# A change to a kernel

A Trainium2 kernel in Tile. Each change is traced through the code before it is run; then its result is given, and at the end why.

## The inputs

From the reference program:

~~~python
D_MODEL = 1024
BATCH = 1
SEQ = 512
DEPTH = 2
DEC_BATCH = 8
DEC_SEQ = 16
PAST_LEN = 256
CHUNK = 64
N_PREV_CHUNKS = 8
WINDOW = N_PREV_CHUNKS * CHUNK
BAND = (N_PREV_CHUNKS + 1) * CHUNK
N_HEADS = 8
HEAD_DIM = 64
ATTN_W = N_HEADS * HEAD_DIM
CONV_W = 512
CONV_K = 3
REL_CLIP = 128
N_REL = 2 * REL_CLIP + 1
D_FF = 2816
EPS = 1e-6
NEG_INF = -1e30
IN_COLS = 3 * CONV_W + 3 * ATTN_W + 2 * D_MODEL
kernel_name = "hybrid_shortconv_chunkband_macaron_step"
_drawn_inputs = setup_inputs
def setup_inputs(seed: int = 0) -> dict:
    key = jax.random.key(seed)
    ks = jax.random.split(key, 24)
    f32 = jnp.float32
    kv_rows = min(WINDOW, PAST_LEN)
    def nrm(k, shape, scale):
        return jax.random.normal(k, shape, f32) * scale
    def gain(k, shape):
        return 1.0 + 0.02 * jax.random.normal(k, shape, f32)
    return {
        "x_prompt": nrm(ks[0], (BATCH, SEQ, D_MODEL), 1.0),
        "x_sample": nrm(ks[1], (DEC_BATCH, DEC_SEQ, D_MODEL), 1.0),
        "cache_k": nrm(ks[2], (DEPTH, DEC_BATCH, kv_rows, N_HEADS, HEAD_DIM), 1.0),
        "cache_v": nrm(ks[3], (DEPTH, DEC_BATCH, kv_rows, N_HEADS, HEAD_DIM), 1.0),
        "state_conv": nrm(ks[4], (DEPTH, DEC_BATCH, CONV_K - 1, CONV_W), 1.0),
        "norm_ffn1": gain(ks[5], (DEPTH, D_MODEL)),
        "w_ffn1_gu": nrm(ks[6], (DEPTH, D_MODEL, 2 * D_FF), D_MODEL ** -0.5),
        "w_ffn1_down": nrm(ks[7], (DEPTH, D_FF, D_MODEL), D_FF ** -0.5),
        "norm_mix": gain(ks[8], (DEPTH, D_MODEL)),
        "w_in": nrm(ks[9], (DEPTH, D_MODEL, IN_COLS), D_MODEL ** -0.5),
        "b_gate": nrm(ks[10], (DEPTH, 2 * D_MODEL), 0.02),
        "w_conv": nrm(ks[11], (DEPTH, CONV_K, CONV_W), CONV_K ** -0.5),
        "rel_bias": nrm(ks[12], (DEPTH, N_HEADS, N_REL), 0.1),
        "w_conv_out": nrm(ks[13], (DEPTH, CONV_W, D_MODEL), CONV_W ** -0.5),
        "w_attn_out": nrm(ks[14], (DEPTH, ATTN_W, D_MODEL), ATTN_W ** -0.5),
        "w_o": nrm(ks[15], (DEPTH, D_MODEL, D_MODEL), D_MODEL ** -0.5),
        "norm_ffn2": gain(ks[16], (DEPTH, D_MODEL)),
        "w_ffn2_gu": nrm(ks[17], (DEPTH, D_MODEL, 2 * D_FF), D_MODEL ** -0.5),
        "w_ffn2_down": nrm(ks[18], (DEPTH, D_FF, D_MODEL), D_FF ** -0.5),
        "norm_final": gain(ks[19], (D_MODEL,)),
    }
def setup_inputs(seed=0):
    import zlib
    import numpy as np
    out = dict(_drawn_inputs(seed))
    spreads = {}
    factors = {'norm_ffn1': 3.304,
     'b_gate': 29.241,
     'rel_bias': 20.466,
     'norm_ffn2': 5.412,
     'norm_final': 8.049}
    for name, (base, spread) in spreads.items():
        noise = np.random.default_rng([zlib.crc32(name.encode()), seed]).standard_normal(out[name].shape)
        drawn = base * np.exp(spread * noise) if base else spread * noise
        out[name] = __import__('jax').numpy.asarray(drawn.astype(out[name].dtype))
    for name, factor in factors.items():
        out[name] = (out[name] * factor).astype(out[name].dtype)
    return out
~~~

## The kernel

This version passes the check below. Parts that the changes do not touch are left out, as marked.

~~~python
from contextlib import ExitStack
import numpy as np
import concourse.bass as bass
import concourse.tile as tile
from concourse import mybir
from concourse._compat import with_exitstack
from concourse.masks import make_identity
F32 = mybir.dt.float32
F32R = mybir.dt.float32r
AF = mybir.ActivationFunctionType
ALU = mybir.AluOpType
PSUM = bass.MemoryType.PSUM
P = 128
D = 1024
L = 2
SEQ = 512
NB = 8
TS = 16
T = SEQ + NB * TS
HT = T // 2
PAST = 256
H = 8
HD = 64
AW = H * HD
CW = 512
FF = 2816
KT = D // P
FT = FF // P
FH = FT // 2
CT = CW // P
CHUNK = 64
CLIP = 128
CH = 1024
EPS = 1e-6
NEG = -1e30
USEG = 2 + TS
NP = KT // 2
NT = T // P
GP = 4
FFNS = {"a0": ((4, 2, 4, 4, 4, 4), 4), "b0": ((2, 4, 4, 4, 8), 0),
        "a1": ((2, 4, 4, 4, 4, 4), 0), "b1": ((2, 4, 4, 4, 5, 3), 0)}
PARTS = slice(0, 3 * P), slice(3 * P, T)
XT4, XN6, XT7, X21, X22, X11, XT5 = range(7)
UW = 2 + SEQ + NB * USEG
O_G1, O_GM, O_G2, O_GF = 0, L * KT, 2 * L * KT, 3 * L * KT
O_BG = O_GF + KT
O_WC = O_BG + L * 2 * KT
O_ST = O_WC + L * 3 * CT
NSM = O_ST + L * CT * NB * 2
# ... lines 50 to 63 left out
def mixer_order():
    out = [("g", m) for m in range(GP)] + [("co", m) for m in range(GP)]
    for b, name in enumerate(("co", "ao")):
        for m in range(0 if b else GP, KT, 2):
            out += [("gu", b * KT + m), (name, m), (name, m + 1)]
    return out + [("o", m) for m in range(KT)]
def kinds():
    out = []
    def plain(n):
        out.extend([8] * (n // 8) + [n % 8] * (n % 8 > 0))
# ... lines 74 to 91 left out
        for what, _ in mixer_order():
# ... lines 93 to 101 left out
def two(ps):
    return ps[:, :, :HT]
def halves(t):
    return t.rearrange("p (a b) -> p a b", a=2)
@with_exitstack
def trunk(ctx: ExitStack, tc: tile.TileContext, xin, wst, small, pbias, samplebias, kcache, vcache,
          yout, ko, vo, co):
    nc = tc.nc
    PE, DVE, ACT, POOL, SP = nc.tensor, nc.vector, nc.scalar, nc.gpsimd, nc.sync
    cp = ctx.enter_context(tc.tile_pool(name="cp", bufs=1))
    xp = ctx.enter_context(tc.tile_pool(name="xp", bufs=1))
    hp = ctx.enter_context(tc.tile_pool(name="hp", bufs=KT))
    wp = ctx.enter_context(tc.tile_pool(name="wp", bufs=3))
    tp = ctx.enter_context(tc.tile_pool(name="tp", bufs=4))
    sp = ctx.enter_context(tc.tile_pool(name="sp", bufs=2))
    ps2 = ctx.enter_context(tc.tile_pool(name="ps2", bufs=2, space=PSUM))
    ps1 = ctx.enter_context(tc.tile_pool(name="ps1", bufs=4, space=PSUM))
    ORDERED = {mybir.EngineType.PE, mybir.EngineType.DVE, mybir.EngineType.Activation}
    def acc(name):
        return ps2.tile([P, 2, 512], F32, tag="acc", name=name)
    def att(name):
        return ps1.tile([P, 512], F32, tag="att", name=name)
    def tmp(name):
        return tp.tile([P, UW], F32, tag="t", name=name)[:, :T]
    def split(hi, lo, src):
        ACT.copy(hi, src)
        DVE.tensor_tensor(out=lo, in0=src, in1=hi.bitcast(F32), op=ALU.subtract)
# ... lines 129 to 137 left out
    raws, ready = [], []
    sums, pool = {}, [None]
    def load(i):
        while len(raws) <= i:
            n = len(raws)
            raw = wp.tile([P, CH], F32, tag="raw", name=f"raw{n}", bufs=3)
            raws.append(raw)
            SP.dma_start(raw, wst[n])
        return raws[i]
    def add(out, a, b):
        DVE.tensor_tensor(out=out, in0=a, in1=b, op=ALU.add)
# ... lines 149 to 151 left out
    def source(i):
        if i >= len(slabs):
            return None
        if i not in sources:
# ... lines 156 to 161 left out
            else:
                rb = load(n + 1)
                if arg == 1 and kind == "gu":
                    st = sums[n] = pool[0].tile([P, CH], F32, tag="s65", name=f"s65_{n}", bufs=1)
# ... lines 166 to 168 left out
                elif arg == 1:
                    flush()
                    st = sums[n] = att(f"s6_{n}")
                    add(ra[:, h1], ra[:, h1], rb[:, h1])
                    add(st, ra[:, h1], rb[:, h2])
                    add(rb[:, h1], rb[:, h1], rb[:, h2])
                    sources[i] = [(st, h1), (rb, h1)]
                elif arg == 2:
                    if kind == "gu":
                        add(ra[:, h1], ra[:, h1], rb[:, h1])
                    add(ra[:, h2], sums.pop(n)[:, h1], ra[:, h2])
                    sources[i] = [(ra, whole)]
                else:
# ... lines 182 to 184 left out
    def prep(i):
# ... lines 186 to 189 left out
        hi = wp.tile([P, CH], F32R, tag="whi", name=f"whi{i}", bufs=3)
        lo = wp.tile([P, CH], F32R, tag="wlo", name=f"wlo{i}", bufs=3)
# ... lines 192 to 198 left out
    def flush():
        for lo, src, hi in pending:
            DVE.tensor_tensor(out=lo, in0=src, in1=hi.bitcast(F32), op=ALU.subtract)
        pending.clear()
    used = [0]
    def slab(hold=False):
        flush()
        i = used[0]
        used[0] += 1
        while len(ready) < min(i + 2, len(slabs)):
            prep(len(ready))
            flush()
        prep(i + 2)
        if not hold:
            flush()
        return ready[i], slabs[i]
    def ahead():
        source(len(ready))
    def begin():
        prep(used[0] + 2)
    def quiet():
        used[0] += 1
        return ready[used[0] - 1]
    def chunk():
        return slab()[0]
    hold = [False]
    class Tiles:
        def __init__(self):
            self.cur = None
            self.at = self.n = 0
        def take(self):
            if self.at == self.n:
                self.cur, (kind, _, width) = slab(hold[0])
                assert kind == "plain"
                self.at, self.n = 0, width // P
            j = self.at
            self.at += 1
            return tuple(c[:, j * P : (j + 1) * P] for c in self.cur)
    tiles = Tiles()
    def steps(ps, ops, at=()):
        n = len(ops)
        for k, (xh, xl) in enumerate(ops):
            if k in at:
                at[k]()
            wh, wl = tiles.take()
            for j, (w, x) in enumerate(((wh, xh), (wh, xl), (wl, xh))):
                for a in range(2):
                    PE.matmul(ps[:, a, :HT], w, x[:, a * HT : (a + 1) * HT],
                              start=k == 0 and j == 0, stop=k == n - 1 and j == 2)
            if k < n - 1:
                yield
    def product(ps, ops, at=()):
        for _ in steps(ps, ops, at):
            pass
    def block(ps, s, half, ops, ks, start, stop):
        for kp in ks:
            w = [z[:, (half * NP + kp) * P : (half * NP + kp + 1) * P] for z in s]
            xh, xl = ops(kp)
            for j, (a, b) in enumerate(((w[0], xh), (w[0], xl), (w[1], xh))):
                PE.matmul(ps, a, b, start=start and kp == 0 and j == 0,
                          stop=stop and kp == NP - 1 and j == 2, skip_group_check=True)
    sm = cp.tile([P, NSM], F32, name="sm")
    ACT.dma_start(sm, small)
    ident = cp.tile([P, P], F32, name="ident")
    make_identity(nc, ident)
    ones = cp.tile([P, P], F32, name="ones")
    POOL.memset(ones, 1.0)
    epst = cp.tile([P, 1], F32, name="epst")
    POOL.memset(epst, EPS)
    early = cp.tile([P, 1], F32, name="early")
    less = cp.tile([P, L * KT], F32, name="less")
    POOL.tensor_scalar(out=less, in0=sm[:, O_GM : O_GM + L * KT], scalar1=-1.0, scalar2=None, op0=ALU.mult)
    x = [xp.tile([P, T], F32, name=f"x{k}") for k in range(KT)]
    for k in range(KT):
        SP.dma_start(x[k], xin[:, k, :])
        if k == 0:
            raws.append(wp.tile([P, CH], F32, tag="raw", name="raw0", bufs=3))
        if k % 2 == 0:
            c = slice(k * P, (k + 2) * P)
            SP.dma_start(raws[0][:, c], wst[0][:, c])
    def norm(name, goff, ssum):
        out = []
        for k in range(KT):
            g = sm[:, goff + k : goff + k + 1]
            hi = hp.tile([P, T], F32R, tag="hhi", name=f"hhi{name}_{k}")
            lo = hp.tile([P, T], F32R, tag="hlo", name=f"hlo{name}_{k}")
            ACT.activation(hi, x[k], AF.Copy, scale=g)
            DVE.scalar_tensor_tensor(out=lo, in0=x[k], scalar=g, in1=hi.bitcast(F32),
                                     op0=ALU.mult, op1=ALU.subtract)
            out.append((hi, lo))
        for k in range(KT):
            if k == 0:
                ACT.activation(ssum, x[k], AF.Square)
            else:
                sq = tmp(f"sq{name}_{k}")
                ACT.activation(sq, x[k], AF.Square)
                DVE.tensor_tensor(out=ssum, in0=ssum, in1=sq, op=ALU.add)
        st = Stats(name)
        st.caps = sp.tile([P, T], F32, tag="rr", name=f"caps{name}", bufs=2)
        st.rr = sp.tile([P, T], F32, tag="rr", name=f"rr{name}", bufs=2)
        def stats():
            st.sums([ssum], att(f"nps{name}"))
            st.roots()
            st.turn(ssum, st.r)
            for a in range(2):
                c = slice(a * HT, (a + 1) * HT)
                ps = att(f"nbc{name}_{a}")[:, :HT]
                PE.matmul(ps, ones, ssum[:, c], start=True, stop=True)
                ACT.copy(st.rr[:, c], ps)
        return out, st, stats
    class Stats:
        def __init__(self, name):
            self.name = name
            self.s = sp.tile([P, NT], F32, tag="nrms", name=f"nrms{name}", bufs=3)
            self.r = sp.tile([P, NT], F32, tag="ninv", name=f"ninv{name}", bufs=2)
        def sums(self, parts, ps):
            self.ps = ps
            for c in range(NT):
                for i, z in enumerate(parts):
                    PE.matmul(ps[:, c : c + 1], z[:, c * P : (c + 1) * P], ones[:, 0:1],
                              start=i == 0, stop=i == len(parts) - 1)
        def roots(self):
            ACT.activation(self.s, self.ps[:, :NT], AF.Sqrt, bias=epst[:, 0:1], scale=1.0 / D)
            DVE.reciprocal(self.r, self.s)
        def turn(self, out, r):
            n = out.shape[1] // P
            DVE.tensor_tensor(out=out.rearrange("p (c t) -> p c t", c=n),
                              in0=ident.unsqueeze(1).to_broadcast([P, n, P]),
                              in1=r.unsqueeze(2).to_broadcast([P, n, P]), op=ALU.mult)
    def scaled(out, ps, rr):
        DVE.tensor_tensor(out=halves(out), in0=two(ps), in1=halves(rr), op=ALU.mult)
    class Expand(Stats):
        def __init__(self, fp, name, goff, prev):
            super().__init__(name)
            self.fp, self.goff, self.prev = fp, goff, prev
            self.ssum = fp.tile([P, T], F32, tag="ssum", name=f"ssum{name}", bufs=1)
            self.rho = fp.tile([P, T], F32, tag="rho", name=f"rho{name}", bufs=1)
            self.ops, self.late = [], []
            self.sq = self.rest = self.rr = None
            self.known = False
        def final(self, m, square=True):
            kp, odd = divmod(m, 2)
            n = f"{self.name}_{kp}"
            if not odd:
                self.E = self.fp.tile([P, 3, HT], F32, name=f"xe{n}", tag="even", bufs=1)
                hi = self.fp.tile([P, 7, HT], F32R, name=f"xhi{n}", tag=f"xhi{kp}")
                lo = self.fp.tile([P, 7, HT], F32R, name=f"xlo{n}", tag=f"xlo{kp}")
                self.ops.append((hi, lo))
            else:
                O = self.fp.tile([P, 5, HT], F32, name=f"xo{n}", tag="odd", bufs=1)
            E = self.E
            hi, lo = self.ops[kp]
            end = m == KT - 1
            if square:
                self.square(m)
            g = sm[:, self.goff + m : self.goff + m + 1]
            B = O[:, 3:5] if odd else E[:, 0:3:2]
# ... lines 356 to 374 left out
                def rest():
                    ACT.copy(hi[:, 0:3], O[:, 0:3])
                    self.late.append((lo[:, 0:3], O[:, 0:3], hi[:, 0:3]))
                    if end:
                        self.flush()
# ... lines 380 to 386 left out
        def flush(self):
            for lo, src, hi in self.late:
                DVE.tensor_tensor(out=lo, in0=src, in1=hi.bitcast(F32), op=ALU.subtract)
            self.late.clear()
        def weights(self, m):
            if m == KT - 3:
                source(used[0] + 3)
            elif m == KT - 1:
                self.flush()
                ahead()
                flush()
                begin()
        def square(self, m):
            if m == 0:
                ACT.activation(self.ssum, x[0], AF.Square)
            else:
                self.sq = tmp(f"sq{self.name}_{m}")
                ACT.activation(self.sq, x[m], AF.Square)
        def add(self):
            if self.sq is not None:
                add(self.ssum, self.ssum, self.sq)
            self.sq = None
        def total(self, ps):
            self.sums([self.ssum], ps)
        def root(self):
            ACT.activation(self.s, self.ps[:, :NT], AF.Sqrt, bias=epst[:, 0:1], scale=1.0 / D)
        def diagonal(self):
            DVE.reciprocal(self.r, self.s)
            if self.prev is not None:
                DVE.tensor_tensor(out=self.r, in0=self.r, in1=self.prev.s, op=ALU.mult)
            self.turn(self.ssum, self.r)
        def spread(self, ps):
            for a in range(2):
                c = slice(a * HT, (a + 1) * HT)
                PE.matmul(ps[a], ones, self.ssum[:, c], start=True, stop=True)
            for a in range(2):
                ACT.copy(self.rho[:, a * HT : (a + 1) * HT], ps[a])
            ACT.activation(early, epst, AF.Silu)
            self.known = True
        def inverse(self):
            self.rr = sp.tile([P, T], F32, tag="rr", name=f"rr{self.name}", bufs=2)
            DVE.tensor_tensor(out=self.rr, in0=self.rho, in1=self.prev.rr, op=ALU.mult)
    def opening(fp, name, goff, n, put, tails):
# ... lines 430 to 432 left out
        whi, wlo = (wp.tile([P, CH], F32R, tag=f"w{t}", name=f"w{t}0", bufs=3) for t in ("hi", "lo"))
        ready.append((whi, wlo))
        for k in range(KT):
            g = sm[:, goff + k : goff + k + 1]
            hi = hp.tile([P, T], F32R, tag="hhi", name=f"hhi{name}_{k}")
            lo = hp.tile([P, T], F32R, tag="hlo", name=f"hlo{name}_{k}")
# ... lines 439 to 451 left out
        def out(i):
# ... lines 453 to 461 left out
            u = tmp(f"u{name}_{j}") if j > 1 else sp.tile([P, T], F32, tag="rr", name=f"u{name}_{j}", bufs=2)
# ... lines 463 to 468 left out
        def begun():
            ex.total(att(f"nps{name}"))
            ex.root()
            ex.diagonal()
        at = {2: {4: begun}, 3: {1: lambda: ex.spread([att(f"nbc{name}_{a}")[:, :HT] for a in range(2)])}}
        for i in range(2 * n):
            ps.append(acc(f"po{name}_{i}"))
            product(ps[i], h, at.get(i, {}))
            if i > 1:
# ... lines 478 to 503 left out
        def parts(j, u):
            hi = hp.tile([P, T], F32R, tag="hhi", name=f"ahi{name}_{j}")
            lo = hp.tile([P, T], F32R, tag="hlo", name=f"alo{name}_{j}")
            split(hi, lo, u)
            put(j, (hi, lo))
# ... lines 509 to 512 left out
    def gate_up(fp, n, ex, first, turned, tails, put, j):
        pa, pb, pc = (att(f"p{i}{n}")[:, :HT] for i in "abc")
        def cap(name):
            return fp.tile([P, HT], F32, tag="cap", name=f"{name}{n}", bufs=4)
        def mul(ps, s, half, x, ks, start, stop):
            block(ps, s, half, lambda kp: tuple(z[:, x] for z in ex.ops[kp]), ks, start, stop)
# ... lines 519 to 522 left out
        rho = ex.rho
        if first:
            new = not ex.known
            s0, s1 = quiet(), quiet()
# ... lines 527 to 554 left out
            def third():
                mul(pc, s2, 1, X22, every, False, True)
                add(u[:, t2], pc, u2)
            if new:
                third()
                ex.total(acc(f"nps{n}")[:, 0])
                ex.root()
                ex.diagonal()
# ... lines 563 to 566 left out
            if new:
                nbc = acc(f"nbc{n}")
                ex.spread([nbc[:, a, :HT] for a in range(2)])
            DVE.tensor_tensor(out=g[:, t2], in0=g[:, t2], in1=rho[:, t2], op=ALU.mult)
            if not new:
# ... lines 572 to 606 left out
        def tail():
            begin()
            DVE.tensor_tensor(out=g, in0=g, in1=rho, op=ALU.mult)
            DVE.tensor_tensor(out=u, in0=u, in1=g, op=ALU.mult)
            flush()
            hi = hp.tile([P, T], F32R, tag="hhi", name=f"ahi{n}")
            lo = hp.tile([P, T], F32R, tag="hlo", name=f"alo{n}")
            split(hi, lo, u)
            put(j, (hi, lo))
            ahead()
        tails.append(tail)
        if first and turned:
            tails.append(ex.inverse)
    def ffn(name, fp, ex, goff, after, end=False):
# ... lines 621 to 627 left out
        for what, a in ffn_order(name):
# ... lines 629 to 642 left out
                nxt.all([act[j] for j in js])
                break
            for m, js in a:
                pd = acc(f"pd{name}_{js[0]}_{m}")
                product(pd, [act[j] for j in js])
                done = nxt and m == KT - 1
                if nxt:
                    nxt.weights(m)
                DVE.scalar_tensor_tensor(out=halves(x[m]), in0=two(pd), scalar=0.5,
                                         in1=halves(x[m]), op0=ALU.mult, op1=ALU.add)
                if not done:
                    flush()
                if nxt:
                    nxt.final(m)
        hold[0] = False
        if not nxt:
            flush()
        return nxt
    def mixer(l, after):
        with tc.tile_pool(name=f"yp{l}", bufs=1, reuse_waits="tile") as yp:
            yas = yp.tile([P, CT, T], F32, name=f"ya{l}")
            h, st, stats = norm(f"m{l}", O_GM + l * KT, yas[:, 0, :])
            rr = st.rr
            ycs = [yp.tile([P, T], F32, name=f"yc{l}_{c}") for c in range(CT)]
            with tc.tile_pool(name=f"mp{l}", bufs=2, reuse_waits="tile") as mp:
                cn = mp.tile([P, CT, 2 * (1 + NB)], F32, name=f"cn{l}", bufs=1)
                gates = {}
                def gate(m, then=None):
                    for _ in gate_steps(m, then):
                        pass
                def gate_steps(m, then=None):
                    pg = acc(f"pgate{l}_{m}")
                    yield from steps(pg, h)
                    if then:
                        then()
                    gates[m] = tmp(f"g{l}_{m}")
                    scaled(gates[m], pg, rr)
                    sigmoid(gates[m], m)
                def sigmoid(g, m, scale=1.0):
                    bg = O_BG + l * 2 * KT + m
                    ACT.activation(g, g, AF.Sigmoid, bias=sm[:, bg : bg + 1], scale=scale)
                def others():
                    for c in range(CT):
                        yield from conv(l, c, h, rr, cn, ycs[c])
                    POOL.dma_start(co[l], cn)
                    for m in range(2):
                        yield from gate_steps(m)
                        yield
                with tc.manual_schedule(engines={mybir.EngineType.PE}):
                    attention(l, h, st, stats, mp, yas, others())
            with tc.tile_pool(name=f"gp{l}", bufs=1, reuse_waits="tile") as gp, \
                 tc.manual_schedule(engines=ORDERED):
                hold[0] = True
                mo = outputs(l, gp, h, st, ycs, yas, gate, sigmoid, gates)
        ex = after(st)
        with tc.manual_schedule(engines=ORDERED):
            hold[0] = True
            for m in range(KT):
                po = acc(f"po{l}_{m}")
                product(po, mo)
                ex.weights(m)
                DVE.tensor_tensor(out=halves(x[m]), in0=two(po), in1=halves(x[m]), op=ALU.add)
                if m < KT - 1:
                    flush()
                ex.final(m)
        return ex
    def outputs(l, gp, h, st, ycs, yas, gate, sigmoid, gates):
        rr, t1, t2 = st.rr, slice(0, HT), slice(HT, T)
        spare = [gp.tile([P, 2, T], F32, name=f"mm{l}_{i}") for i in range(2)]
        mm = ycs + [spare[i // 2][:, i % 2] for i in range(CT)]
        ts = [tuple(gp.tile([P, 4, HT], F32R, name=f"t{i}{l}_{kp}") for i in ("hi", "lo"))
              for kp in range(NP)]
        A, B = (0, 1), (2, 3)
        def operands(kp, two):
            z = spare[kp % 2].rearrange("p a (b t) -> p (a b) t", b=2)
            (xe, ge), (xo, go) = ((x[k], O_GM + l * KT + k) for k in (2 * kp, 2 * kp + 1))
            ge, no, go = sm[:, ge : ge + 1], less[:, go - O_GM : go - O_GM + 1], sm[:, go : go + 1]
            if two is A:
                ACT.activation(z[:, 3], xe[:, t2], AF.Copy, scale=ge)
            for o, a, s, b in (((1, xe[:, t1], ge, 3), (0, xo[:, t2], no, 1)) if two is A else
                               ((2, xo[:, t2], go, 3), (3, xo[:, t1], no, 0))):
                DVE.scalar_tensor_tensor(out=z[:, o], in0=a, scalar=s, in1=z[:, b],
                                         op0=ALU.mult, op1=ALU.subtract)
            c = slice(two[0], two[1] + 1)
            ACT.copy(ts[kp][0][:, c], z[:, c])
        def rest(kp, two):
            z = spare[kp % 2].rearrange("p a (b t) -> p (a b) t", b=2)
            c = slice(two[0], two[1] + 1)
            DVE.tensor_tensor(out=ts[kp][1][:, c], in0=z[:, c], in1=ts[kp][0][:, c].bitcast(F32),
                              op=ALU.subtract)
        def halves_of_h(odd, c):
            return lambda kp: tuple(z[:, c] for z in h[2 * kp + odd])
        def made(i):
            return lambda kp: tuple(z[:, i] for z in ts[kp])
        X11, X21, X22 = halves_of_h(0, t1), halves_of_h(1, t1), halves_of_h(1, t2)
# ... lines 738 to 740 left out
        def gate_pair(m, then=None):
            n = f"{l}_{m}"
            pa, pb, pc = (att(f"q{i}{n}")[:, :HT] for i in "abc")
            u, g = gates[m], gates[m + 1] = tmp(f"g{n}"), tmp(f"g{n}_1")
            c5 = gp.tile([P, HT], F32, tag="cap", name=f"c5_{n}")
# ... lines 746 to 775 left out
        def parts(pool, tag, name, src):
            hi, lo = (pool.tile([P, T], F32R, tag=f"{tag}{i}", name=f"{name}{i}") for i in ("hi", "lo"))
            split(hi, lo, src)
            return hi, lo
        def out(m, y, then=None):
            py = acc(f"py{l}_{m}")
            product(py, y)
            if then:
                then()
            g = gates[m]
            if m < KT:
                DVE.tensor_tensor(out=halves(mm[m]), in0=two(py), in1=halves(g), op=ALU.mult)
            else:
                DVE.tensor_tensor(out=halves(g), in0=two(py), in1=halves(g), op=ALU.mult)
                add(mm[m - KT], mm[m - KT], g)
            flush()
        yc, ya, mo = [], [], []
        def take(y, name, srcs):
            for c, src in enumerate(srcs):
                y.append(parts(gp, f"y{c}", f"{name}{l}_{c}", src))
        def give(ms):
            for m in ms:
                mo.append(parts(hp, "h", f"m{l}_{m}", mm[m]))
        gate(2, lambda: (flush(), take(yc, "yc", ycs), operands(0, A), operands(0, B)))
        flush()
        gate(3, lambda: (rest(0, A), rest(0, B), operands(1, A), operands(1, B)))
        rest(1, A)
        rest(1, B)
        operands(2, A)
        flush()
        out(0, yc)
        rest(2, A)
        operands(3, A)
        out(1, yc)
        rest(3, A)
        operands(2, B)
        out(2, yc)
        rest(2, B)
        operands(3, B)
        out(3, yc)
        rest(3, B)
        for m in range(GP, 2 * KT, 2):
            gate_pair(m, (lambda: take(ya, "ya", [yas[:, c, :] for c in range(CT)])) if m == KT else None)
            y = yc if m < KT else ya
            last = m == 2 * KT - 2
            out(m, y, (lambda: give(range(3))) if last else None)
            out(m + 1, y, (lambda: give(range(3, 6))) if last else None)
        give(range(6, KT))
        return mo
    def attention(l, h, norms, stats, mp, yas, others):
        rr = norms.rr
        npair = H // 2
        nt = T // P
        NQ = SEQ // P
        KS = PAST + TS
        bd = mp.tile([P, NB, npair, 2 * TS], F32, name=f"bd{l}", bufs=1)
        POOL.memset(bd, 0.0)
        ks = mp.tile([P, npair, NB * TS], F32, name=f"ks{l}", bufs=1)
        qa, ka = {}, {}
        def qproj(p):
            pq = acc(f"pq{l}_{p}")
            yield from steps(pq, h, {5: stats} if p == 0 else {})
            t = qa[p] = mp.tile([P, T], F32, name=f"q{l}_{p}", tag="q")
            DVE.scalar_tensor_tensor(out=halves(t), in0=two(pq), scalar=HD ** -0.5,
                                     in1=halves(rr), op0=ALU.mult, op1=ALU.mult)
            for e in range(2):
                r = slice(e * HD, (e + 1) * HD)
                POOL.tensor_copy(bd[r, :, p, e * TS : (e + 1) * TS],
                                 t[r, SEQ:].rearrange("p (b t) -> p b t", b=NB))
            yield
        def kproj(p):
            pk = acc(f"pk{l}_{p}")
            yield from steps(pk, h)
            t = ka[p] = mp.tile([P, T], F32, name=f"k{l}_{p}", tag="k")
            scaled(t, pk, rr)
            POOL.dma_start(ko[l, :, p, :], t)
            POOL.tensor_copy(ks[:, p, :], t[:, SEQ:])
            yield
        def work():
            for p in range(1, npair):
                yield from qproj(p)
                yield from kproj(p)
            yield from others
        def fill(n):
            for _ in range(n):
                next(stream, None)
        for _ in qproj(0):
            pass
        for _ in kproj(0):
            pass
        stream = work()
        rc = norms.r
        pv2 = [acc(f"pv{l}_{i}") for i in range(2)]
        pv = [pv2[t // 2][:, t % 2, :] for t in range(4)] + [att(f"pv{l}_4")]
        for c in range(KT // 2):
            wh, wl = chunk()
            for kk in range(2):
                xh, xl = h[2 * c + kk]
                for t in range(nt):
                    for j, (w, xx) in enumerate(((wh, xh), (wh, xl), (wl, xh))):
                        PE.matmul(pv[t], xx[:, t * P : (t + 1) * P],
                                  w[:, kk * AW : (kk + 1) * AW],
                                  start=c == 0 and kk == 0 and j == 0,
                                  stop=c == KT // 2 - 1 and kk == 1 and j == 2)
        vs = []
        for t in range(nt):
            vt = mp.tile([P, AW], F32, name=f"v{l}_{t}", bufs=1)
            ACT.activation(vt, pv[t], AF.Copy, scale=rc[:, t : t + 1])
            POOL.dma_start(vo[l, t], vt)
            vs.append(vt)
        vnew = vs[NQ]
        offs = [sum(P * (i + 1) for i in range(n)) for n in range(NQ)]
        weights = {}
        def scores(p):
            heads = [2 * p + e for e in range(2)]
            bias, ss, st = [], [], []
            for hh in heads:
                n = f"{l}_{hh}"
                bias.append(mp.tile([P, SEQ], F32, name=f"bias{n}", tag="bias"))
                POOL.dma_start(bias[-1], pbias[l, hh])
                POOL.memset(bias[-1][0:CHUNK, SEQ - CHUNK :], NEG)
                ss.append(mp.tile([P, offs[-1] + SEQ], F32, name=f"s{n}", tag="s"))
                st.append(mp.tile([P, 4, NQ], F32, name=f"st{n}", tag="st"))
            for i in (0, NQ - 1, *range(1, NQ - 1)):
                w = (i + 1) * P
                if i == NQ - 1:
                    both = acc(f"pss{l}_{p}")
                    pss = [both[:, e, :w] for e in range(2)]
                else:
                    pss = [att(f"pss{l}_{hh}_{i}")[:, :w] for hh in heads]
                for e in range(2):
                    r = slice(e * HD, (e + 1) * HD)
                    PE.matmul(pss[e], qa[p][r, i * P : (i + 1) * P], ka[p][r, :w], start=True, stop=True)
                for e in range(2):
                    DVE.tensor_tensor_reduce(
                        out=ss[e][:, offs[i] : offs[i] + w], in0=pss[e], in1=bias[e][:, SEQ - w :],
                        scale=1.0, scalar=NEG, op0=ALU.add, op1=ALU.max, accum_out=st[e][:, 0, i : i + 1])
            for e, hh in enumerate(heads):
                weigh(hh, ss[e], st[e])
        def weigh(hh, s, st):
            softmax(s, st, [(offs[i], (i + 1) * P) for i in range(NQ)])
            weights[hh] = s
        def values(p):
            pt = [mp.tile([P, offs[-1] + SEQ], F32, name=f"pt{l}_{2 * p + e}", tag="pt") for e in range(2)]
            at = [sum(P * (NQ - i) for i in range(j)) for j in range(NQ)]
            def turn(j, e):
                w = (NQ - j) * P
                s = weights[2 * p + e]
                ptp = att(f"ptp{l}_{2 * p + e}_{j}")[:, :w]
                for i in range(j, NQ):
                    PE.transpose(ptp[:, (i - j) * P : (i - j + 1) * P],
                                 s[:, offs[i] + j * P : offs[i] + (j + 1) * P], ident)
                (ACT.copy if e else DVE.tensor_copy)(pt[e][:, at[j] : at[j] + w], ptp)
            for j in range(NQ):
                for e in range(2):
                    turn(j, e)
                if j % 2:
                    yield
            py = att(f"py{l}_{p}")
            for j in range(NQ):
                for e in range(2):
# ... lines 937 to 939 left out
            ACT.copy(yas[:, p, 0:SEQ], py)
            yield
        fill(4)
        for p in range(npair):
            scores(p)
            fill(12)
            vals = values(p)
            next(vals)
            fill(2)
            next(vals)
            fill(2)
            next(vals)
        sbias = mp.tile([P, KS], F32, name=f"sbias{l}", bufs=1)
        POOL.dma_start(sbias, samplebias[l])
        G = 4
        held, ptx = {}, [None]
        def sscores(b):
            n = f"{l}_{b}"
            kc = mp.tile([P, npair * KS], F32, name=f"kc{n}", tag="kc")
            kc = kc.rearrange("p (a k) -> p a k", a=npair)
            SP.dma_start(kc[:, :, :PAST], kcache[l, b])
            vraw = mp.tile([P, offs[-1] + SEQ], F32, name=f"vc{n}", tag="s")
            vraw = vraw[:, : 2 * AW].rearrange("p (a k) -> p a k", a=2)
            SP.dma_start(vraw, vcache[l, b])
            rows = slice(b * TS, (b + 1) * TS)
            vn = mp.tile([TS, AW], F32, name=f"vn{n}", tag="vn")
            SP.dma_start(vn, vnew[rows])
            POOL.tensor_copy(kc[:, :, PAST:], ks[:, :, rows])
            pss = att(f"spss{n}")[:, :KS]
            for p in range(npair):
                PE.matmul(pss[32 * p : 32 * p + 32], bd[:, b, p, :], kc[:, p, :],
                          start=True, stop=True)
            s = mp.tile([P, KS], F32, name=f"ss{n}", tag="ss")
            st = mp.tile([P, 4, NQ], F32, name=f"sst{n}", tag="st")
            DVE.tensor_tensor_reduce(out=s, in0=pss, in1=sbias, scale=1.0, scalar=NEG,
                                     op0=ALU.add, op1=ALU.max, accum_out=st[:, 0, 0:1])
            softmax(s, st, [(0, KS)], False)
            held[b] = s, st, vraw, vn
        def svalues(b):
            n = f"{l}_{b}"
            s, st, vraw, vn = held[b]
            ptp = att(f"sptp{n}")
            for j in range(2):
                PE.transpose(ptp[:, j * P : (j + 1) * P], s[:, j * P : (j + 1) * P], ident)
            PE.transpose(ptp[:TS, 2 * P : 3 * P], s[:, PAST:], ident)
            pt = mp.tile([P, 2, P], F32, name=f"spt{n}", tag="spt")
            pn = mp.tile([TS, P], F32, name=f"spn{n}", tag="spn")
            ACT.copy(pt, ptp[:, : 2 * P].rearrange("p (a b) -> p a b", a=2))
            DVE.tensor_copy(pn, ptp[:TS, 2 * P : 3 * P])
            yield
            pys = att(f"spy{n}")[:, :P]
            for j, (w, v) in enumerate(((pn, vn), (pt[:, 0], vraw[:, 0]), (pt[:, 1], vraw[:, 1]))):
                for p in range(npair):
                    r = slice(32 * p, 32 * p + 32)
                    PE.matmul(pys[r], w[:, r], v[:, p * P : (p + 1) * P], start=j == 0, stop=j == 2)
            yx = mp.tile([P, P], F32, name=f"yx{n}", tag="yx")
            ACT.activation(yx, pys, AF.Copy, scale=st[:, 3, 0:1])
            yield
            if b % G == 0:
                ptx[0] = att(f"ptx{n}")
            PE.transpose(ptx[0][:, (b % G) * P : (b % G + 1) * P], yx, ident)
            if b % G == G - 1:
                c0 = SEQ + (b + 1 - G) * TS
                for e in range(2):
                    r = slice(e * HD, (e + 1) * HD)
                    (ACT.copy if e else DVE.tensor_copy)(
                        yas[r, :, c0 : c0 + G * TS].rearrange("p a (b t) -> p a b t", b=G),
                        ptx[0][r].rearrange("p (b a e t) -> p a b e t", b=G, a=npair, e=2)[:, :, :, e, :])
        sscores(0)
        sscores(1)
        for b in range(NB):
            vals = svalues(b)
            fill(7 + b % 2)
            next(vals)
            fill(2)
            next(vals)
            if b + 2 < NB:
                sscores(b + 2)
            fill(2)
            next(vals, None)
        fill(KT * KT)
    def softmax(s, st, parts, whole=True):
        n = len(parts)
        DVE.tensor_scalar(out=st[:, 1, :n], in0=st[:, 0, :n], scalar1=-1.0, scalar2=None, op0=ALU.mult)
        for i, (o, w) in enumerate(parts):
            ACT.activation(s[:, o : o + w], s[:, o : o + w], AF.Exp, bias=st[:, 1, i : i + 1],
                           accum_out=st[:, 2, i : i + 1])
        DVE.reciprocal(st[:, 3, :n], st[:, 2, :n])
        for i, (o, w) in enumerate(parts if whole else ()):
            DVE.tensor_scalar(out=s[:, o : o + w], in0=s[:, o : o + w], scalar1=st[:, 3, i : i + 1],
                              scalar2=None, op0=ALU.mult)
    def conv(l, c, h, rr, cn, y):
        n = f"{l}_{c}"
        pc = acc(f"pc{n}")
        yield from steps(pc, h)
        ct = tmp(f"ct{n}")
        scaled(ct, pc, rr)
        yield
        pv = acc(f"pcv{n}")
        yield from steps(pv, h)
        vt = tmp(f"vt{n}")
        scaled(vt, pv, rr)
        u = tp.tile([P, UW], F32, name=f"u{n}", tag="t")
        us = u[:, 2 + SEQ :].rearrange("p (b t) -> p b t", b=NB)
        POOL.memset(u[:, 0:2], 0.0)
        o = O_ST + (l * CT + c) * NB * 2
        POOL.tensor_copy(us[:, :, 0:2], sm[:, o : o + NB * 2].rearrange("p (b t) -> p b t", b=NB))
        DVE.tensor_tensor(out=u[:, 2 : 2 + SEQ], in0=ct[:, :SEQ], in1=vt[:, :SEQ], op=ALU.mult)
        samp = lambda z: z[:, SEQ:].rearrange("p (b t) -> p b t", b=NB)
        DVE.tensor_tensor(out=us[:, :, 2:], in0=samp(ct), in1=samp(vt), op=ALU.mult)
        POOL.tensor_copy(cn[:, c, 0:2], u[:, SEQ : SEQ + 2])
        POOL.tensor_copy(cn[:, c, 2:].rearrange("p (b t) -> p b t", b=NB), us[:, :, TS:])
        wc = [sm[:, O_WC + (l * 3 + j) * CT + c :][:, 0:1] for j in range(3)]
        ACT.activation(y[:, :SEQ], u[:, 0:SEQ], AF.Copy, scale=wc[0])
        ACT.activation(samp(y), us[:, :, 0:TS], AF.Copy, scale=wc[0])
        for j in (1, 2):
            DVE.scalar_tensor_tensor(out=y[:, :SEQ], in0=u[:, j : j + SEQ], scalar=wc[j],
                                     in1=y[:, :SEQ], op0=ALU.mult, op1=ALU.add)
            DVE.scalar_tensor_tensor(out=samp(y), in0=us[:, :, j : j + TS], scalar=wc[j],
                                     in1=samp(y), op0=ALU.mult, op1=ALU.add)
        yield
        pb = acc(f"pb{n}")
        yield from steps(pb, h)
        bt = tmp(f"bt{n}")
        scaled(bt, pb, rr)
        DVE.tensor_tensor(out=y, in0=y, in1=bt, op=ALU.mult)
        yield
    class Final:
        def __init__(self):
            self.st = Stats("f")
            self.ssum = [pool[0].tile([P, c.stop - c.start], F32, tag=t, name=f"fsum{a}", bufs=1)
                         for a, (c, t) in enumerate(zip(PARTS, ("ssum", "rho")))]
        def all(self, ops):
            ws = [[tiles.take() for _ in ops] for m in range(KT)]
            flush()
            rr = sp.tile([P, PARTS[0].stop], F32, tag="rr", name="frr", bufs=2)
            A, B = PARTS
            for m in range(KT):
                self.product(0, m, ops, ws[m])
                self.take(0, m, m < KT - 1)
            ends = self.ssum[0], self.sq
            for m in range(KT):
                self.product(1, m, ops, ws[m])
                if m == 1:
                    self.ps = att("npsf0")[:, : A.stop // P]
                    for b in range(A.stop // P):
                        for i, z in enumerate(ends):
                            PE.matmul(self.ps[:, b : b + 1], z[:, b * P : (b + 1) * P], ones[:, 0:1],
                                      start=i == 0, stop=i == 1)
                    self.root(0)
                if m == 4:
                    ACT.copy(rr, self.spread(0))
                if m == 5:
                    self.ps = acc("npsf1")[:, :, 0]
                    self.add(self.ssum[1], True)
                if m > 4:
                    self.add(self.sq)
                self.take(1, m, m < 4)
                if m == 2:
                    self.turn(0)
                for k in {5: (0,), 6: (1, 2)}.get(m, ()):
                    self.out(k, A, rr)
            self.add(self.sq, False, True)
            self.root(1)
            for k in range(3, 6):
                self.out(k, A, rr)
            self.turn(1)
            for k in range(6, KT):
                self.out(k, A, rr)
            ps = self.spread(1)
            for k in range(KT):
                self.out(k, B, ps)
        def product(self, a, m, ops, ws):
            n = PARTS[a].stop - PARTS[a].start
            self.pd = att(f"pdf{a}_{m}")[:, :n]
            for k, ((xh, xl), (wh, wl)) in enumerate(zip(ops, ws)):
                for j, (w, z) in enumerate(((wh, xh), (wh, xl), (wl, xh))):
                    PE.matmul(self.pd, w, z[:, PARTS[a]], start=k == 0 and j == 0,
                              stop=k == len(ops) - 1 and j == 2)
        def take(self, a, m, added):
            xm = x[m][:, PARTS[a]]
            DVE.scalar_tensor_tensor(out=xm, in0=self.pd, scalar=0.5, in1=xm, op0=ALU.mult, op1=ALU.add)
            self.sq = self.ssum[a] if m == 0 else tmp(f"sqf{a}_{m}")[:, : xm.shape[1]]
            ACT.activation(self.sq, xm, AF.Square)
            if m and added:
                add(self.ssum[a], self.ssum[a], self.sq)
        def add(self, z, start=False, stop=False):
            for b in range(2):
                PE.matmul(self.ps[:, b : b + 1], z[:, b * P : (b + 1) * P], ones[:, 0:1],
                          start=start, stop=stop)
        def root(self, a):
            cs = slice(PARTS[a].start // P, PARTS[a].stop // P)
            ACT.activation(self.st.s[:, cs], self.ps, AF.Sqrt,
                           bias=epst[:, 0:1], scale=1.0 / D)
        def turn(self, a):
            cs = slice(PARTS[a].start // P, PARTS[a].stop // P)
            DVE.reciprocal(self.st.r[:, cs], self.st.s[:, cs])
            self.st.turn(self.ssum[a], self.st.r[:, cs])
        def spread(self, a):
            ps = att(f"nbcf{a}")[:, : PARTS[a].stop - PARTS[a].start]
            PE.matmul(ps, ones, self.ssum[a], start=True, stop=True)
            return ps
        def out(self, k, c, rr):
            DVE.scalar_tensor_tensor(out=x[k][:, c], in0=x[k][:, c], scalar=sm[:, O_GF + k : O_GF + k + 1],
                                     in1=rr, op0=ALU.mult, op1=ALU.mult)
            (ACT if c == PARTS[1] and k % 2 else SP).dma_start(yout[:, k, c], x[k][:, c])
    fp = ExitStack()
    def open_pool(name):
        pool[0] = fp.enter_context(tc.tile_pool(name=name, bufs=1, reuse_waits="tile"))
# ... lines 1149 to 1155 left out
        def after(st):
            open_pool(f"fp{l}")
            return Expand(pool[0], f"b{l}", O_G2 + l * KT, st)
# ... lines 1159 to 1166 left out
def _cols(w):
    k, m = w.shape
    return w.reshape(k // P, P, m // P, P).transpose(2, 0, 1, 3)
def _stream(i):
    def chunks(tiles):
        if not tiles:
            return np.zeros((0, P, CH), np.float32)
        t = np.concatenate([z.reshape(-1, P, P) for z in tiles])
        t = np.concatenate([t, np.zeros((-len(t) % 8, P, P), t.dtype)])
        return t.reshape(-1, 8, P, P).transpose(0, 2, 1, 3).reshape(-1, P, CH)
    out = []
    for l in range(L):
# ... lines 1179 to 1203 left out
        B, C, V = _cols(B), _cols(C), _cols(V)
# ... lines 1205 to 1221 left out
    def cols(a):
        return a.reshape(-1, P).T
    st = i["state_conv"].reshape(L, NB, 2, CT, P).transpose(4, 0, 3, 1, 2).reshape(P, -1)
# ... lines 1225 to 1235 left out
_OUTS = {
# ... lines 1237 to 1241 left out
def kernel(**inputs):
    import concourse.bacc as _bacc
    from concourse.bass_utils import run_bass_kernel_spmd as _run
    nc = _bacc.Bacc("TRN2", target_bir_lowering=False, num_devices=1)
    arrays, args = {}, []
    for name, a in _layout(inputs).items():
        a = np.ascontiguousarray(a)
        arrays[f"in_{name}"] = a
        args.append(nc.dram_tensor(f"in_{name}", a.shape, mybir.dt.from_np(a.dtype), kind="ExternalInput").ap())
    for name, shape in _OUTS.items():
        args.append(nc.dram_tensor(f"out_{name}", shape, F32, kind="ExternalOutput").ap())
# ... lines 1253 to 1272 left out
~~~

## The check

Each version is built for the chip and then run in the instruction-level simulator with its race detector on. The run must end, and the outputs must be finite and agree with the reference within bounds. A version can fail by a data race, a semaphore race, a deadlock, NaN or inf, wrong values, a read of memory that it has not written, or a refusal by the build. The simulator fills memory that was never written with NaN and refuses most reads of bytes that still belong to an earlier tile. Tile gives a tile its slot at its first write; tiles of one tag take their slots in the order in which the code first writes them, while other ready work may be reordered; a deadlock over slots is found when the kernel is built. The race detector takes semaphore waits and drains, with what follows from them, as order. Queue order serves between TensorE's matmuls and transposes, except in the row-tile case below; on another engine it does not order a compute instruction's write after an earlier compute instruction's read, whatever the distance. It also counts as data races, when nothing orders them, two engines on one PSUM bank and 32-partition quadrant, reads included; two matmuls from different row tiles of one tiling mode into one bank and quadrant; and two Pool instructions in which different Q7 cores both read or both write the same 16 partitions, the cores being counted from each operand's start partition. A wait on an engine's compute instruction covers its earlier compute instructions. Most reads of SBUF or PSUM bytes last written under another tensor's name are refused, padding included.

## Change 1, to the kernel above

~~~diff
--- before.py
+++ after.py
@@ -245,8 +245,7 @@
                 for a in range(2):
                     PE.matmul(ps[:, a, :HT], w, x[:, a * HT : (a + 1) * HT],
                               start=k == 0 and j == 0, stop=k == n - 1 and j == 2)
-            if k < n - 1:
-                yield
+            yield
     def product(ps, ops, at=()):
         for _ in steps(ps, ops, at):
             pass
@@ -296,16 +295,17 @@
         st = Stats(name)
         st.caps = sp.tile([P, T], F32, tag="rr", name=f"caps{name}", bufs=2)
         st.rr = sp.tile([P, T], F32, tag="rr", name=f"rr{name}", bufs=2)
-        def stats():
+        def sums():
             st.sums([ssum], att(f"nps{name}"))
             st.roots()
             st.turn(ssum, st.r)
+        def spread():
             for a in range(2):
                 c = slice(a * HT, (a + 1) * HT)
                 ps = att(f"nbc{name}_{a}")[:, :HT]
                 PE.matmul(ps, ones, ssum[:, c], start=True, stop=True)
                 ACT.copy(st.rr[:, c], ps)
-        return out, st, stats
+        return out, st, (sums, spread)
     class Stats:
         def __init__(self, name):
             self.name = name
@@ -687,7 +687,6 @@
                     POOL.dma_start(co[l], cn)
                     for m in range(2):
                         yield from gate_steps(m)
-                        yield
                 with tc.manual_schedule(engines={mybir.EngineType.PE}):
                     attention(l, h, st, stats, mp, yas, others())
             with tc.tile_pool(name=f"gp{l}", bufs=1, reuse_waits="tile") as gp, \
@@ -834,7 +833,7 @@
         qa, ka = {}, {}
         def qproj(p):
             pq = acc(f"pq{l}_{p}")
-            yield from steps(pq, h, {5: stats} if p == 0 else {})
+            yield from steps(pq, h)
             t = qa[p] = mp.tile([P, T], F32, name=f"q{l}_{p}", tag="q")
             DVE.scalar_tensor_tensor(out=halves(t), in0=two(pq), scalar=HD ** -0.5,
                                      in1=halves(rr), op0=ALU.mult, op1=ALU.mult)
@@ -842,15 +841,13 @@
                 r = slice(e * HD, (e + 1) * HD)
                 POOL.tensor_copy(bd[r, :, p, e * TS : (e + 1) * TS],
                                  t[r, SEQ:].rearrange("p (b t) -> p b t", b=NB))
-            yield
         def kproj(p):
             pk = acc(f"pk{l}_{p}")
-            yield from steps(pk, h)
+            yield from steps(pk, h, dict(zip((1, 6), stats)) if p == 0 else {})
             t = ka[p] = mp.tile([P, T], F32, name=f"k{l}_{p}", tag="k")
             scaled(t, pk, rr)
             POOL.dma_start(ko[l, :, p, :], t)
             POOL.tensor_copy(ks[:, p, :], t[:, SEQ:])
-            yield
         def work():
             for p in range(1, npair):
                 yield from qproj(p)
@@ -859,14 +856,12 @@
         def fill(n):
             for _ in range(n):
                 next(stream, None)
-        for _ in qproj(0):
-            pass
-        for _ in kproj(0):
-            pass
+        first, second = qproj(0), kproj(0)
+        for z in [first] * KT + [second] * (KT - 1) + [first, second, second]:
+            next(z, None)
         stream = work()
         rc = norms.r
-        pv2 = [acc(f"pv{l}_{i}") for i in range(2)]
-        pv = [pv2[t // 2][:, t % 2, :] for t in range(4)] + [att(f"pv{l}_4")]
+        pv = [att(f"pv{l}_{i}") for i in range(nt - 1)] + [acc(f"pv{l}_{nt - 1}")[:, 0]]
         for c in range(KT // 2):
             wh, wl = chunk()
             for kk in range(2):
@@ -1009,12 +1004,12 @@
         sscores(1)
         for b in range(NB):
             vals = svalues(b)
-            fill(7 + b % 2)
+            fill(6 + b % 2)
             next(vals)
-            fill(2)
-            next(vals)
+            fill(3)
             if b + 2 < NB:
                 sscores(b + 2)
+            next(vals)
             fill(2)
             next(vals, None)
         fill(KT * KT)
@@ -1034,7 +1029,6 @@
         yield from steps(pc, h)
         ct = tmp(f"ct{n}")
         scaled(ct, pc, rr)
-        yield
         pv = acc(f"pcv{n}")
         yield from steps(pv, h)
         vt = tmp(f"vt{n}")
@@ -1057,13 +1051,11 @@
                                      in1=y[:, :SEQ], op0=ALU.mult, op1=ALU.add)
             DVE.scalar_tensor_tensor(out=samp(y), in0=us[:, :, j : j + TS], scalar=wc[j],
                                      in1=samp(y), op0=ALU.mult, op1=ALU.add)
-        yield
         pb = acc(f"pb{n}")
         yield from steps(pb, h)
         bt = tmp(f"bt{n}")
         scaled(bt, pb, rr)
         DVE.tensor_tensor(out=y, in0=y, in1=bt, op=ALU.mult)
-        yield
     class Final:
         def __init__(self):
             self.st = Stats("f")
~~~

### Trace

1. Hunks in order.
 - `steps`: yields after every k, the last included, so a caller's evacuation runs on the following `next`.
 - `norm`: `stats` is split into `sums` (att `nps`, `st.s`, `st.r`, `ssum`) and `spread` (att `nbc_0/1`, `st.rr`).
 - `others`, `qproj`, `kproj`, `conv`: their own trailing `yield`s go.
 - `kproj(0)`: takes `sums` at k=1 and `spread` at k=6; `qproj(0)` takes none.
 - Start of `attention`: q0 and k0 are interleaved by hand.
 - `pv`: four att tiles and one half of an acc tile, in place of two acc tiles and one att.
 - Sample loop: fills become 6+b%2, 3, 2, and `sscores(b + 2)` moves ahead of the second `next(vals)`. Tags touched: kc, s, vn, ss, st, att.

2. Does each generator keep its step count? A projection gave 7 yields in `steps` plus one of its own; it now gives 8 in `steps`. A conv gave 3*8 and gives 24; a gate gave 8 and gives 8. The stream is 6*8 + 4*24 + 2*8 = 160 yields. The fills are 4 + 4*16 + (8*11 + 4) = 160 before and after. The last gate's evacuation then lies past yield 160, and `fill(KT * KT)` runs it, since `next(stream, None)` goes on to exhaustion. `product` and `gate` exhaust their loops, so the extra yield changes nothing there.

3. Start of attention. `[first] * KT` issues all eight k of q0 into acc `pq`, leaving its evacuation for later. `[second] * (KT - 1)` issues k0 for k=0..6. The call `at[1]` gives `sums` (nps matmuls, Sqrt, reciprocal, turn into `ssum`) and `at[6]` gives `spread`, which writes both halves of `st.rr`. The next `first` runs q0's tail, which reads `rr`; its writer is already issued under the same name. Then `second` issues k=7, and the last `second` runs `scaled(t, pk, rr)`. Is any tail lost? `first` gets 9 calls and `second` 9, just what 8 yields and a tail require.

4. Weight order. `tiles.take()` is called eight times for q0, then seven and one for k0, with no other take between. `chunk()` comes after. The slab order of the stream is unchanged, and the assertion `kind == "plain"` sees the same slabs. The bodies of `source` and `prep` are partly unprinted; their sequence of calls is as before.

5. PSUM at this point. acc has 2 slots: pq0 in one, pk0 in the other, both evacuated before `pv[4]` is first written. att has 4: nps, nbc_0, nbc_1, all read by instructions issued earlier. The first trip over t=0..3 takes four att slots and t=4 takes one acc slot, `[:, 0]` being 512 fp32, a whole bank, equal to AW. Can these five wait for one another? Each slot's earlier reader (ACT copies, DVE tails) depends on no pv matmul, so no cycle arises. Their groups each sit in a separate bank, so `first_mm` of one clears nothing of another; the Trainium skill's PSUM page limits that clearing to the bank and quadrants written. Middle and last trips (c=2, c=3, kk=1) only add to them, and `stop` falls on c=3, kk=1, j=2.

6. After pv, ACT copies each `pv[t]` with `rc[:, t : t + 1]`; `norms.r` was written in `sums`. `fill(4)` starts q1 in the other acc slot. `both` in `scores(0)` waits for pv4's evacuation, already issued. Later, one open stream tile and `both` use the two slots; `both` is read by the reduces in the same `scores`. When a stream step crosses from one product to the next, the old evacuation is issued before the new tile's first matmul, so the new tile always has a slot to wait for.

7. Late evacuation against consumers. q(p) is written in call 16(p-1)+9 and k(p) in call 16p+1. `scores(p)` comes after 4+16p calls, so both exist: for p=1, k1 at call 17 against 20; for p=3, 49 against 52. `ks` and `bd` are complete at call 49, ahead of `sscores(0)` at 68. Tag q with two buffers: q2 is written at call 25, after `scores(1)` at 20.

8. The moved `sscores(b + 2)`, with mp at bufs=2. For b=0 it is issued after ptp/pt/pn of batch 0 but before the `pys` matmuls and `yx`. Slots wanted from batch 0:
 - kc: read only by spss(0), already issued.
 - ss: read by the transposes of the first part, already issued.
 - s (vraw) and vn: still to be read by pys(0).
 - st: still to be read by `yx` (`scale=st[:, 3, 0:1]`).
So the new DMAs of vraw and vn, and the `tensor_tensor_reduce` that first writes st(2), wait for instructions later in the code.

9. Is that a cycle? Only PE is held to code order. On PE: spss(2), then pys(0), then the stream, then ptx. spss(2) needs kc(2), bd and an att slot. kc(2) comes from an SP DMA issued before vraw's, plus a Pool copy from `ks`; neither needs pys(0). pys(0) needs pt, pn, vn(0), vraw(0), all issued earlier, and an att slot. yx(0) on ACT needs pys(0) and the yx slot. Then st(0) is released and reduce(2) runs. exp(2) precedes yx(0) in the code on ACT, but ACT is not in `engines={mybir.EngineType.PE}`, so the ready yx(0) may go first. The graph runs one way.

10. att during that wait: spss(2) stays held until reduce(2). With ptp(0) and spy(0) that is three; ptx makes four from b=0 on. For b=1: ptx(0), spss(3), ptp(1), spy(1), exactly four, and ptp is released by pt/pn in any case. At b=4 the old ptx has been read by the yas copies at b=3. For b=6 and 7, `b + 2 < NB` is false and nothing moves. No fifth live tile is needed. A wait that SP makes at vraw(2) holds only loads whose PE users come after pys(0).

11. Overwriting hazards: vraw, vn and st are distinct tiles, so release covers every accessor, later pys(0) and yx(0) among them. `turn(ssum, st.r)` rewrites `ssum` after the nps matmuls read it; both are on one tracked tile. PSUM row tiles inside pys and scores are untouched, and the new neighbours spss(b+2) and spy(b) are in different att banks.

12. Remaining: the `tmp` order in `conv` (ct, vt, u, bt) is as it was, and `cn` goes out after the fourth conv's tail. No shape or dtype is new, and SBUF does not grow.

13. Weighing: no fault was met. The riskiest new access is the first write of st(b+2) and vraw(b+2) while batch b's are still to be read. It is closed by the release after `ACT.activation(yx, pys, AF.Copy, scale=st[:, 3, 0:1])`, and by spss(b+2) needing only kc. Were a fault to appear, it would be a slot deadlock there. The forecast is that the version should pass.

Verdict before the run: it passes the check (chance of passing: 82 in 100).

### Result

The version passed the check. It also gave the right result on a Trainium2 chip.

## Why change 1 passed

A near version read memory that it had not written, or went out of bounds:

~~~text
RuntimeError: Attempt to read data for sbuf tensor rrm0_4491 (id: 532) accessed memory that's potentially conflicting with
  - ua0_0_369 (line 463, id: 63)
~~~

From that version to this one:

~~~diff
--- before.py
+++ after.py
@@ -246,6 +246,5 @@
                     PE.matmul(ps[:, a, :HT], w, x[:, a * HT : (a + 1) * HT],
                               start=k == 0 and j == 0, stop=k == n - 1 and j == 2)
-            if k < n - 1:
-                yield
+            yield
     def product(ps, ops, at=()):
         for _ in steps(ps, ops, at):
@@ -689,5 +688,4 @@
                     for m in range(2):
                         yield from gate_steps(m)
-                        yield
                 with tc.manual_schedule(engines={mybir.EngineType.PE}):
                     attention(l, h, st, stats, mp, yas, others())
@@ -844,5 +842,4 @@
                 POOL.tensor_copy(bd[r, :, p, e * TS : (e + 1) * TS],
                                  t[r, SEQ:].rearrange("p (b t) -> p b t", b=NB))
-            yield
         def kproj(p):
             pk = acc(f"pk{l}_{p}")
@@ -852,5 +849,4 @@
             POOL.dma_start(ko[l, :, p, :], t)
             POOL.tensor_copy(ks[:, p, :], t[:, SEQ:])
-            yield
         def work():
             for p in range(1, npair):
@@ -861,8 +857,7 @@
             for _ in range(n):
                 next(stream, None)
-        for _ in qproj(0):
-            pass
-        for _ in kproj(0):
-            pass
+        first, second = qproj(0), kproj(0)
+        for z in [first] * KT + [second] * (KT - 1) + [first, second, second]:
+            next(z, None)
         stream = work()
         rc = norms.r
@@ -1035,5 +1030,4 @@
         ct = tmp(f"ct{n}")
         scaled(ct, pc, rr)
-        yield
         pv = acc(f"pcv{n}")
         yield from steps(pv, h)
@@ -1058,5 +1052,4 @@
             DVE.scalar_tensor_tensor(out=samp(y), in0=us[:, :, j : j + TS], scalar=wc[j],
                                      in1=samp(y), op0=ALU.mult, op1=ALU.add)
-        yield
         pb = acc(f"pb{n}")
         yield from steps(pb, h)
@@ -1064,5 +1057,4 @@
         scaled(bt, pb, rr)
         DVE.tensor_tensor(out=y, in0=y, in1=bt, op=ALU.mult)
-        yield
     class Final:
         def __init__(self):
~~~

The fragile place is `rr`. Both versions give `stats` to `kproj(0)`, so `ACT.copy(st.rr[:, c], ps)` is issued at its k=6. But q0's evacuation reads it: `in1=halves(rr)`.

In the near version `for _ in qproj(0): pass` exhausts q0, evacuation included, before `kproj(0)` starts. That reads `rrm0` before its first write, while the bytes still belong to the earlier tile of tag "rr". The message says just this: `rrm0_4491` conflicts with `ua0_0_369`, which `opening` takes from `sp` under that tag. The reader is likely the q0 `scalar_tensor_tensor`; the message does not name it.

What keeps this version right is `[first] * KT + [second] * (KT - 1) + [first, second, second]`, together with the unconditional `yield` in `steps`. Eight calls stop q0 after its last matmul; seven calls take k0 through k=6, `spread` included; only the ninth call of `first` runs the evacuation. With the old `if k < n - 1`, the eighth call would already have run it (not run).

The rule comes from the message and the statement of the check: most reads of bytes still under another tile's name are refused. Tile orders a read after writes that the code has already issued.

The trace in hindsight. The forecast was right. Step 3 decided it: it counted nine calls for each generator and found the writer of `rr` issued before q0's tail. Step 13 ranked `st(b+2)` and `vraw(b+2)` as the riskiest access, though the near version failed at `rr`, a place that step 3 had already closed.

Recounted, 6*8 + 4*24 + 2*8 and 4 + 64 + 92 both give 160, and the calls 9, 17, 49, 52 and 68 stand. Step 4 rested partly on the unprinted `source` and `prep`. The pass settles the doubts about slot cycles in steps 5, 9 and 10.

To carry over. When a statistic's computation moves from one generator to a later one, count the `next` calls and check that each consumer's tail is issued only after the call that first writes the shared tile.
